# A change to a kernel

A Trainium2 kernel in raw Bass. Each change is traced through the code before it is run; then its result is given, and at the end why.

## The inputs

From the reference program:

~~~python
D_MODEL = 1024
BATCH = 1
SEQ = 1024
DEPTH = 1
PLE_DIM = 256
D_CONF = D_MODEL // 2
D_SC = D_MODEL // 2
N_GROUPS_CONF = 8
N_GROUPS_SC = 8
CONF_KERNEL = 31
SC_KERNEL = 3
FFN_KERNEL = 3
D_FF = 2816
EPS = 1e-6
W_IN_COLS = 2 * D_CONF + 3 * D_SC + 2 * D_MODEL
GRID_W = 64
CTX_LEN = 256
D_MIX = D_MODEL
D_ATTN = D_MIX // 2
D_POOL = D_MIX - D_ATTN
MLA_HEADS = 4
QK_NOPE_DIM = 128
QK_ROPE_DIM = 64
QK_HEAD_DIM = QK_NOPE_DIM + QK_ROPE_DIM
V_HEAD_DIM = D_ATTN // MLA_HEADS
Q_LORA_RANK = 256
KV_LORA_RANK = 128
ROPE_AXIS_DIM = QK_ROPE_DIM // 2
ROPE_BASE = 10000.0
POOL_WINDOWS = (2, 4, 8, 16)
POOL_GROUPS = len(POOL_WINDOWS)
POOL_GROUP_DIM = D_POOL // POOL_GROUPS
Q_BLOCK = 128
NORM_EPS = 1e-6
OFF_CQ = 0
OFF_CKV = OFF_CQ + Q_LORA_RANK
OFF_KR = OFF_CKV + KV_LORA_RANK
OFF_GA = OFF_KR + QK_ROPE_DIM
OFF_PIN = OFF_GA + D_ATTN
OFF_GP = OFF_PIN + D_POOL
D_IN_PROJ = OFF_GP + D_POOL
_drawn_inputs = setup_inputs
def setup_inputs(seed=0):
    out = dict(first_inputs(seed))
    for name, value in second_inputs(seed + 1).items():
        if name != "x":
            out[name + "_2"] = value
    return out
def setup_inputs(seed=0):
    import zlib
    import numpy as np
    out = dict(_drawn_inputs(seed))
    spreads = {}
    factors = {'b_gate': 8.0,
     'conv_a_b': 4.79,
     'ln_a_g': 3.21,
     'ln_a_b': 8.0,
     'conv_f_b': 6.214,
     'g_ple': 7.987,
     'ctx_2': 8.0,
     'c_ctx_2': 8.0,
     'b_mod_2': 5.488,
     'norm_g_2': 3.107,
     'q_lora_g_2': 8.0,
     'w_uq_2': 4.478,
     'kv_lora_g_2': 8.0,
     'q_norm_g_2': 8.0,
     'k_norm_g_2': 8.0,
     'pool_scale_2': 4.412}
    for name, (base, spread) in spreads.items():
        noise = np.random.default_rng([zlib.crc32(name.encode()), seed]).standard_normal(out[name].shape)
        drawn = base * np.exp(spread * noise) if base else spread * noise
        out[name] = __import__('jax').numpy.asarray(drawn.astype(out[name].dtype))
    for name, factor in factors.items():
        out[name] = (out[name] * factor).astype(out[name].dtype)
    return out
~~~

## The kernel

This version passes the check below. Parts that the changes do not touch are left out, as marked.

~~~python
import concourse.bass as bass
from concourse import mybir
from contextlib import ExitStack
F32 = mybir.dt.float32
F32R = mybir.dt.float32r
ALU = mybir.AluOpType
ACT = mybir.ActivationFunctionType
AX = mybir.AxisListType
P = 128
S = 1024
D = 1024
KD = D // P
# ... lines 13 to 21 left out
CTX = 256
NKEY = S + CTX
KT = NKEY // P
HEADS, NOPE, ROPE, VD = 4, 128, 64, 128
QH = NOPE + ROPE
# ... lines 27 to 32 stand in the diff
    [("conv_a_w", 124), ("conv_a_b", 4)],
    [("b_gate", 16), ("ln_a_g", 4), ("ln_a_b", 4), ("conv_b_w", 12), ("g_ffn", 8), ("conv_f_b", 22),
     ("g_ple", 8), ("g_final", 8), ("norm_g_2", 8), ("b_mod_2", 24), ("q_lora_g_2", 2),
# ... lines 36 to 38 left out
COL = {}
for _b, _bin in enumerate(ROWS):
# ... lines 41 to 44 left out
SLABS = {}
_at = 0
for _name, _n in (("glu", 2 * KC), ("short", 3 * KC), ("mix_b", 2 * KD), ("mix_a", 2 * KD), ("wo", KD),
                  ("ffn", 4), ("ffn_loop", 6 * (NCH - 1)), ("ffn_end", 2), ("w_ple", 2), ("ple", KD), ("ga", 4), ("mla_in", 4),
                  ("pin", 4), ("w_pool", 2), ("pool", 4), ("heads", HEADS), ("out", KD), ("end", 0)):
    SLABS[_name] = _at
    _at += _n
JOBS = {}
_at = 0
for _name, _n in (("x", 8), ("glu", 2 * KC), ("short", 3 * KC), ("mix_b", 2 * KD), ("mix_a", 2 * KD), ("wo", KD),
                  ("ffn", 4), ("ctx", 2), ("p", 2), ("ffn_loop", 12 * (NCH - 1)), ("ffn_end", 8),
                  ("ple", 2 * KD), ("ga", 4), ("mla_in", 6), ("pin", 4), ("pool", 8), ("heads", 0),
                  ("out", KD), ("end", 0)):
    JOBS[_name] = _at
    _at += _n
class Lin:
    def __init__(self, c, n=0, i=0):
        self.c, self.n, self.i = c, n, i
    def __add__(self, k):
        return Lin(self.c + k, self.n, self.i)
    def val(self, k=0):
        return self.c + k + self.n * self.i if self.n else self.c + k
    def half(self):
        return self.c // 2 + (self.n // 2) * self.i if self.n else self.c // 2
    @property
    def slot(self):
        assert self.n % 2 == 0
        return self.c % 2
# ... lines 73 to 75 left out
def build_program(nc, A, out, ydram):
    KB4 = 4096
    TB = 4160
    def at(name, shape, dtype, offset):
        return nc.alloc_sbuf_tensor_at(name, shape, dtype, offset=offset)
# ... lines 81 to 85 left out
    o_xbh = o_xal + 8 * KB4
    o_xbl = o_xbh + 8 * KB4
    o_r = o_xbl + 8 * KB4
    o_c = o_r + 8 * KB4
    o_t = o_c + 3648
    o_rbc = o_t + 4 * TB
# ... lines 92 to 95 left out
    XAh = at("xa_hi", [P, 8, S], F32R, o_xah)
    XAl = at("xa_lo", [P, 8, S], F32R, o_xal)
    XBh = at("xb_hi", [P, 8, S], F32R, o_xbh)
    XBl = at("xb_lo", [P, 8, S], F32R, o_xbl)
# ... lines 100 to 111 left out
    xs = at("x_scaled", [P, 2, D], F32, o_r + 3 * KB4)
    sqj = [at(f"sq_junk{k}", [P, D], F32, o_r + (5 + 2 * k) * KB4) for k in range(2)]
    rows = at("rows", [P, 3, P], F32, o_r + 6 * KB4)
    LPAD = TAPS_A - 1
    gpad = at("glu_pad", [P, KC, S + LPAD + 2], F32, o_r)
    conv = at("conv_a", [P, KC, S], F32, o_xbl)
    modw = at("w_mod", [P, 2, H], F32, o_xah + 6 * KB4)
    modw0 = [at(f"w_mod_first{k}", [P, 4, H], F32, o) for k, o in enumerate((o_xah + 2 * KB4, o_xal + 2 * KB4))]
    modacc = at("mod_acc", [P, 2, H], F32, o_xah + 7 * KB4)
    xcols = [at("x_columns_0", [P, 4, S], F32, o_xbl + 4 * KB4), at("x_columns_1", [P, 4, S], F32, o_xbh + 4 * KB4)]
# ... lines 122 to 132 left out
    wpoolh = at("w_pool_hi", [P, 4, P], F32R, o_t + 15360)
    wpooll = at("w_pool_lo", [P, 4, P], F32R, o_t + 15360 + 2048)
    ga = at("silu_gate_a", [P, HEADS, S], F32, o_xal)
    cosb = at("cosb", [ROPE, S], F32, o_xah)
# ... lines 137 to 147 stand in the diff
    U3 = at("u3", [P, NKEY], F32, o_t + 15360)
    upad = at("u_pad", [P, TB // 4], F32, o_xah)
    wA = at("win_a", [P, TB // 4], F32, o_xah + TB)
# ... lines 151 to 157 stand in the diff
    KNh = at("kn_hi", [P, NKEY], F32R, o_xbh + 12288)
    KNl = at("kn_lo", [P, NKEY], F32R, o_xbh + 17408)
    KRs = at("kr_hi_hi", [P, NKEY], F32R, o_xbh + 22528)
    KRl = at("kr_lo_lo", [P, NKEY], F32R, o_xbh + 27648)
    Vh = at("v_hi", [P, KT, 2 * VD], F32R, o_xbh + 32768)
# ... lines 163 to 169 stand in the diff
    Pr = [at(f"prob{k}", [P, NKEY], F32, o_t + KT * 2 * P * 4 + 5120 * k) for k in range(2)]
    ybuf = at("y_back", [P, 8, S], F32, o_xbh)
    yout = at("out_t", [P, 2, S], F32, o_xbl)
# ... lines 173 to 176 left out
    def sem(name):
        if name not in sems:
            sems[name] = nc.alloc_semaphore(name)
        return sems[name]
    def pair(job, a=0, b=1024, p=P):
        return PS[0:p, 1024 * job.slot + a:1024 * job.slot + b]
    def x_pair(job):
        return PS[:, ST + 1024 * job.slot:ST + 1024 * (job.slot + 1)]
    def f32(ap):
        return ap.bitcast(F32)
# ... lines 187 to 195 left out
    pair_free = [sem("pair_free0"), sem("pair_free1")]
    job_done, split_done, slab_begun = sem("job_done"), sem("split_done"), sem("slab_begun")
    def free(job):
        return pair_free[job.slot], job.half() + 1
    def settle(engine):
        engine.wait_ge(sem("consts_in"), 48)
    def sync_program(sp):
        def load(slab, dst_cols, src, first=False):
            if not first:
                sp.wait_ge(split_done, slab.val(-1))
            sp.dma_start(dst_cols, src).then_inc(raw_in[slab.slot], 16)
        def slab8(slab, w, c, first=False):
            load(slab, raw[:, slab.slot, :].rearrange("p (k n) -> p k n", n=P),
                 w[:, ds(c, P)].rearrange("(k p) n -> p k n", p=P), first)
# ... lines 210 to 213 left out
        L = Lin(SLABS["glu"])
        def x_rows(t, n, arrived):
            sp.dma_start(xn[:, t:t + n, :], A["x"][0, t * P:(t + n) * P, :].rearrange("(t p) f -> p t f", p=P)).then_inc(sem(arrived), 16)
        x_rows(0, 1, "x_in0")
        sp.dma_start(gbc[:, :], A["g_mix"][0:1, :].to_broadcast([P, D])).then_inc(sem("consts_in"), 16)
# ... lines 219 to 221 left out
        sp.wait_ge(sem("xs_ready"), 1)
        x_rows(4, 2, "x_in0")
        slab8(L + 1, w_in, 0, True)
        sp.wait_ge(sem("xs_ready"), 2)
# ... lines 226 to 235 left out
        def x_columns(u, m):
            to = xcols[u][:, m, :] if isinstance(m, int) else xcols[u][:, ds(m), :].rearrange("p o n -> p (o n)")
            sp.dma_start(to.rearrange("p (t f) -> p t f", f=P),
                         A["x"][0, :, ds(m * P + u * 4 * P, P)].rearrange("(t p) f -> p t f", p=P)).then_inc(sem(f"x_in{u}"), 16)
        for name, c, w2, a, b, off in (("mix_b", 3584, A["w_b_out"][0], 0, 3, 5), ("mix_b", 3584, A["w_b_out"][0], 3, 8, -3),
                                       ("mix_a", 2560, A["w_a_out"][0], 0, 2, 0), ("mix_a", 2560, A["w_a_out"][0], 2, 6, 0),
                                       ("mix_a", 2560, A["w_a_out"][0], 6, 8, 0)):
            if (name, a) == ("mix_a", 2):
                sp.wait_ge(job_done, JOBS["mix_a"])
# ... lines 245 to 261 left out
        sp.wait_ge(job_done, JOBS["ffn"])
        sp.dma_start(cstage[:, :, :], A["ctx_2"][0].rearrange("(t p) f -> p t f", p=P)).then_inc(sem("ctx_p_in"), 16)
        sp.dma_start(pstage[:, :, :], A["p"][0, 0].rearrange("(t p) f -> p t f", p=P)).then_inc(sem("ctx_p_in"), 16)
# ... lines 265 to 267 left out
        def mod_rows(k, g):
            sp.wait_ge(sem("mod_mac"), g * 16 + (2 * k + 15))
            sp.dma_start(modw[:, k % 2, :], A["w_mod_2"][0][k * P:(k + 1) * P, ds(g * H + H, H)]).then_inc(sem(f"modw_in{k % 2}"), 16)
# ... lines 271 to 279 left out
        L = Lin(SLABS["ffn_end"])
# ... lines 281 to 283 left out
        with sp.Fori(0, KD // 2) as q:
            for u in range(2):
                slab8(Lin(SLABS["ple"] + u, 2, q), A["w_ple_gate"][0], q * (2 * P) + u * P)
        w2 = A["w_in_2"][0]
        L = Lin(SLABS["ga"])
        for i in range(4):
            slab8(L + i, w2, OFF_GA + i * P)
        sp.wait_ge(sem("rf_bc"), 1)
        sp.dma_start(cosb[:, :], A["rope_cos"]).then_inc(sem("rope_in"), 16)
        sp.dma_start(sinb[:, :], A["rope_sin"]).then_inc(sem("rope_in"), 16)
        for m in range(8):
            sp.wait_ge(sem("y_ready"), m + 1)
            sp.dma_start(ydram[m], R[:, m, :]).then_inc(sem("y_out"), 16)
        L = Lin(SLABS["mla_in"])
# ... lines 298 to 311 stand in the diff
            src = raw[:, L.slot, :]
            load(L, src[:, 0:NOPE], w_kv[:, h * 2 * P:h * 2 * P + NOPE])
            q2 = src[:, NOPE:NOPE + 4 * P].rearrange("p (k c) -> p k c", c=2 * P)
            sp.dma_start(q2[:, :, 0:QH],
                         w_q[:, h * QH:(h + 1) * QH].rearrange("(k p) n -> p k n", p=P)).then_inc(sem(f"head_w{h % 2}"), 16)
            pairs = w_q[:, h * QH + NOPE:(h + 1) * QH].rearrange("(k p) (a u j) -> p k a u j", p=P, u=2, j=16)
            for k in range(2):
                swap = q2[:, k, QH:2 * P].rearrange("p (a u j) -> p a u j", u=2, j=16)
                for u in range(2):
                    sp.dma_start(swap[:, :, u, :], pairs[:, k, :, 1 - u, :]).then_inc(sem(f"head_w{h % 2}"), 16)
            if h % 2 == 0:
                sp.dma_start(src[:, 5 * P:7 * P].rearrange("p (g n) -> p g n", n=VD),
                             w_kv[:, h * 2 * P:(h + 2) * 2 * P].rearrange("p (g n) -> p g n", n=2 * P)[:, :, NOPE:NOPE + VD]
# ... lines 325 to 332 stand in the diff
        L = Lin(SLABS["out"])
        slab8(L, A["w_out_2"][0], 0)
        slab8(L + 1, A["w_out_2"][0], P)
        sp.wait_ge(sem("y_out"), 8 * 16)
        sp.wait_ge(sem("pv_done"), 4 * HEADS)
        for m in range(8):
            sp.dma_start(ybuf[:, m, :], ydram[m]).then_inc(sem("y_in"), 16)
        for m in range(2, 8):
            slab8(L + m, A["w_out_2"][0], m * P)
        for m in range(8):
            sp.wait_ge(sem("on_ready"), m + 1)
            sp.dma_start(out[0, :, m * P:(m + 1) * P].rearrange("(t p) f -> p t f", p=P),
                         onat[:, m % 2, :, :]).then_inc(sem(f"out_done{m % 2}"), 16)
        for k in range(2):
            sp.wait_ge(sem(f"out_done{k}"), 4 * 16)
    def pool_program(pool, n_slabs):
        def split(slab, first=False, lag=0, hi=None, lo=None, n=1024):
# ... lines 350 to 355 left out
            if not first:
                pool.wait_ge(slab_begun, slab.val(-lag))
            nc.gpsimd.tensor_tensor(small[:, 30 + slab.slot:31 + slab.slot], ones[:, 0:1], ones[:, 0:1], ALU.mult)
            nc.gpsimd.tensor_scalar(hi, src, 1.0, 0.0, ALU.mult, ALU.add).then_inc(sem("split_hi"), 1)
            pool.wait_ge(sem("split_hi"), slab.val(1))
            nc.gpsimd.tensor_tensor(lo, src, f32(hi), ALU.subtract).then_inc(split_done, 1)
# ... lines 362 to 402 left out
    def tensor_program(pe):
# ... lines 404 to 415 left out
        def gemm(job, slab, rh, rl, kts, wcol, new_slab=True, n=1024, each_k=None, waited=KD, order=None,
                 col0=0, p=P, begins=1, weights=None, between=None):
            if job.n or job.c >= 2:
                pe.wait_ge(pair_free[job.slot], job.half())
            if new_slab:
                pe.wait_ge(split_done, slab.val(1))
            cuts = [(a, min(a + H, n)) for a in range(0, n, H)]
            order = order or range(kts)
            for n_k, k in enumerate(order):
                if between is not None:
                    between(n_k)
                if each_k is not None and k < waited:
                    pe.wait_ge(each_k[0], each_k[1] + (k + 1))
                if weights is None:
                    w = slice(wcol(k), wcol(k) + P)
                    wh, wl = whi[0:p, slab.slot, w], wlo[0:p, slab.slot, w]
                else:
                    wh, wl = (x[0:p, wcol(k)[0], wcol(k)[1]] for x in weights)
                last = split_products(
                    [pair(job, a, b) for a, b in cuts], wh, wl,
                    [rh[0:p, k, col0 + a:col0 + b] for a, b in cuts],
                    [rl[0:p, k, col0 + a:col0 + b] for a, b in cuts],
                    k == order[0], k == order[-1], begins if new_slab and k == order[0] else None)
            last.then_inc(job_done, 1)
        def w8(k):
            return k * P
        def transposes(job, srcs):
            if job.n or job.c >= 2:
                pe.wait_ge(pair_free[job.slot], job.half())
            for j, src in enumerate(srcs):
                last = nc.tensor.transpose(pair(job, j * P, j * P + P), src, ident[:, :])
            last.then_inc(job_done, 1)
# ... lines 448 to 510 left out
        J, L = Lin(JOBS["mix_b"]), Lin(SLABS["mix_b"])
# ... lines 512 to 524 left out
        J, L = Lin(JOBS["mix_a"]), Lin(SLABS["mix_a"])
# ... lines 526 to 531 left out
        for m in range(KD):
# ... lines 533 to 537 left out
            gemm(Lin(JOBS["wo"] + m), Lin(SLABS["wo"] + m), XAh, XAl, KD, w8, each_k=(sem("mx_lo"), 0) if m == 0 else None)
        def ffn_down(J, L, slot, begins=1):
# ... lines 540 to 550 left out
        J, L = Lin(JOBS["ffn"]), Lin(SLABS["ffn"])
# ... lines 552 to 575 left out
        J, L = Lin(JOBS["ffn_end"]), Lin(SLABS["ffn_end"])
# ... lines 577 to 583 left out
        J, L = Lin(JOBS["ple"]), Lin(SLABS["ple"])
        gemm(J, L, XBh, XBl, KD, w8, each_k=(sem("fx_lo"), 8))
# ... lines 586 to 596 left out
        J, L = Lin(JOBS["ga"]), Lin(SLABS["ga"])
        for i in range(4):
            gemm(J + i, L + i, XBh, XBl, KD, w8, each_k=(sem("h_lo"), 0) if i == 0 else None)
        J, L = Lin(JOBS["mla_in"]), Lin(SLABS["mla_in"])
        pe.wait_ge(sem("h_lo"), 9)
        for k in range(2):
            gemm(J + 2 * k, L + k, XBh, XBl, KD, w8)
            gemm(J + (2 * k + 1), L + k, hch, hcl, KD, w8, new_slab=False, n=CTX)
        for k in range(2):
            gemm(J + (4 + k), L + (2 + k), XBh, XBl, KD, w8)
        pe.wait_ge(sem("kr_sb"), 2)
        for a in (0, H):
            last = mm(PS[0:ROPE, ST + a:ST + a + H], rotm[:, :], krT[:, a:a + H], start=True, stop=True)
        last.then_inc(sem("rot_pe"), 1)
        pe.wait_ge(sem("kr_sq"), 2)
        for t in range(KT):
            last = mm(PS[:, SC + 32 + t:SC + 33 + t], sqkr[:, t * P:(t + 1) * P], ones[0:ROPE, 0:1], start=True, stop=True)
        column_sums(sqck, KT, 0, sem("ck_sq"), 2)
        J, L = Lin(JOBS["pin"]), Lin(SLABS["pin"])
        gemm(J, L, XBh, XBl, KD, w8)
        pe.wait_ge(sem("krot_mul"), 1)
        broadcast(dgck[:, :, :], KT, 6)
        column_sums(cqs[:, 0, :], 8, 16, sem("cq_ss"), 1)
# ... lines 620 to 629 stand in the diff
            mm(out, wh, rl, start=False, stop=False)
            return f, mm(out, wl, rh, start=False, stop=final)
        def key_product(h, c):
            w = slice(0, NOPE)
            slot = Lin(SLABS["heads"] + h).slot
            k = slice(H * c, min(H * (c + 1), NKEY))
            first, last = three(PS[:, k], whi[:, slot, w], wlo[:, slot, w], CKh[:, k], CKl[:, k])
# ... lines 637 to 682 left out
        def scores(g, a, k0, k1, sums=None):
# ... lines 684 to 695 left out
            mm(o, QRs[:, q], KRs[:, k], start=False, stop=False)
            if sums is not None:
                query_sum(sums + 3)
            return mm(o, QRs[:, q], KRl[:, k], start=False, stop=True)
        def pv(g):
# ... lines 701 to 709 left out
                mm(o, Vh[:, k, v], PTh[:, k, :], start=k == 0, stop=False)
                mm(o, Vh[:, k, v], PTl[:, k, :], start=False, stop=False)
                last = mm(o, Vl[:, k, v], PTh[:, k, :], start=False, stop=k == KT - 1)
# ... lines 713 to 720 stand in the diff
            pe.wait_ge(split_done, L.val(1))
            if h:
                pe.wait_ge(sem("s_read"), 8 * h)
                turn(before, 0)
            key_product(h, 0).then_inc(sem("kn_pe"), 1)
# ... lines 726 to 731 stand in the diff
            query_product(h, 0, NOPE, 3)
            if h:
                turn(before, 3)
# ... lines 735 to 747 left out
            if h % 2 == 0:
# ... lines 749 to 751 left out
                for i in range(KT // 2):
                    for k in (2 * i, 2 * i + 1):
                        keys = slice(k * P, (k + 1) * P)
                        o = PS[:, H * (2 + i) + 2 * P * (k % 2):H * (2 + i) + 2 * P * (k % 2 + 1)]
                        mm(o, CKh[:, keys], whi[:, L.slot, wv], start=True, stop=False)
# ... lines 757 to 762 left out
            pe.wait_ge(sem("kr_lo"), 2)
# ... lines 764 to 814 left out
        J, L = Lin(JOBS["out"]), Lin(SLABS["out"])
        for m in range(9):
            if m < 8:
                gemm(J + m, L + m, XAh, XAl, KD, w8, each_k=(sem("br_lo"), 0) if m == 0 else None, waited=4,
# ... lines 819 to 827 left out
    def one(f):
        return f[0], 1
# ... lines 830 to 833 left out
    rql, rqs = small[:, 88:96], small[:, 96:104]
# ... lines 835 to 839 left out
    def scalar_program(act):
        fn = nc.scalar.activation
# ... lines 842 to 907 left out
        def gate_sigmoid(name, a, b, c0):
            with act.Fori(a, b) as m:
                J = Lin(JOBS[name], 2, m)
                act.wait_ge(job_done, J.val(1))
                act.wait_ge(pair_free[1], (J + 1).half())
                fn(T[0][:, 0:S], pair(J), ACT.Sigmoid, bias=dcol("b_gate", m + c0)).then_inc(*one(free(J)))
# ... lines 914 to 924 left out
        fn(rbc[:, :], PS[:, ST:ST + S], ACT.Copy).then_inc(sem("rbc_ready"), 1)
        for i in range(4):
            act.wait_ge(sem("ln_n"), i + 1)
            fn(conv[:, i, :], conv[:, i, :], ACT.Silu, scale=col("ln_a_g", i), bias=col("ln_a_b", i)).then_inc(sem("a_silu"), 1)
            act.wait_ge(sem("a_silu"), i + 1)
            fn(XBh[:, i, :], conv[:, i, :], ACT.Copy).then_inc(sem("branch_hi"), 1)
        gate_sigmoid("mix_b", 7, 8, 8 - 3)
        gate_sigmoid("mix_a", 0, 8, 0)
        for m in range(8):
            act.wait_ge(sem("mix_done"), m + 1)
            if m == 0:
                act.wait_ge(job_done, JOBS["wo"])
            fn(XAh[:, m, :], R[:, m, :], ACT.Copy).then_inc(sem("mx_hi"), 1)
        with act.Fori(0, KD // 2) as q:
            for u in range(2):
# ... lines 940 to 943 left out
                fn(T[0][:, 0:S], PS[:, ST:ST + S], ACT.Copy).then_inc(sem("xt_sb"), 1)
                act.wait_ge(pair_free[u], (J + 0).half() + 1)
                fn(tile(XBh, m), tile(R, m), ACT.Copy, scale=dcol("g_ffn", m)).then_inc(sem("fx_hi"), 1)
# ... lines 947 to 960 left out
        fn(rbc[:, :], PS[:, ST:ST + S], ACT.Copy).then_inc(sem("rbc_ready"), 1)
        def ffn_chunk(n, slot):
            for k in range(2):
# ... lines 964 to 966 left out
                fn(XAh[:, 2 * slot + k, :], T[3][:, 0:S], ACT.Copy).then_inc(sem("f_hi"), 1)
        ffn_chunk(0, 0)
        for t in range(2):
            J = Lin(JOBS["ctx"] + t)
            act.wait_ge(job_done, J.val(1))
            fn(ctxT[:, :, t * P:(t + 1) * P], pair(J).rearrange("p (m n) -> p m n", n=P), ACT.Copy).then_inc(*one(free(J)))
        for k in range(2):
            J = Lin(JOBS["p"] + k)
            act.wait_ge(job_done, J.val(1))
            fn(XAh[:, 4 + k, :], pair(J), ACT.Copy).then_inc(sem("pt_hi"), 1)
# ... lines 977 to 981 left out
        for m in range(KD):
            act.wait_ge(*free(Lin(JOBS["ffn_end"] + m)))
            fn(XBh[:, m, :], R[:, m, :], ACT.Copy, scale=col("g_ple", m)).then_inc(sem("fx_hi"), 1)
# ... lines 985 to 990 left out
        fn(rbc[:, :], PS[:, ST:ST + S], ACT.Copy).then_inc(sem("rbc_ready"), 1)
# ... lines 992 to 1002 left out
        fn(rbc[:, :], PS[:, ST:ST + S], ACT.Copy).then_inc(sem("rh_bc"), 1)
        act.wait_ge(sem("bc_pe"), 5)
        fn(T[3][:, 0:S], PS[:, ST:ST + S], ACT.Copy).then_inc(sem("rf_bc"), 1)
        for m in range(8):
# ... lines 1007 to 1011 left out
            fn(XBh[:, m, :], T[2][:, 0:S], ACT.Copy).then_inc(sem("h_hi"), 1)
# ... lines 1013 to 1015 left out
        fn(hch[:, :, :], ctxT[:, :, :], ACT.Copy).then_inc(sem("h_hi"), 1)
        for i in range(4):
            J = Lin(JOBS["ga"] + i)
            act.wait_ge(job_done, J.val(1))
            fn(ga[:, i, :], pair(J), ACT.Silu).then_inc(*one(free(J)))
        J = Lin(JOBS["mla_in"])
        for k, (j, a, b) in enumerate(((J, 0, S), (J + 1, S, NKEY))):
            act.wait_ge(job_done, j.val(1))
            if k == 0:
                act.wait_ge(sem("y_ready"), 8)
            fn(sqck[:, a:b], pair(j, 0, b - a), ACT.Square).then_inc(sem("ck_sq"), 1)
            fn(ckvT[:, a:b], pair(j, 0, b - a), ACT.Copy).then_inc(*one(free(j)))
        for k, (j, a, b) in enumerate(((J + 2, 0, S), (J + 3, S, NKEY))):
            act.wait_ge(job_done, j.val(1))
            fn(sqkr[:, a:b], pair(j, 0, b - a, ROPE), ACT.Square).then_inc(sem("kr_sq"), 1)
            fn(krT[:, a:b], pair(j, 0, b - a, ROPE), ACT.Copy, scale=col("k_norm_g_2", 1, ROPE)).then_inc(sem("kr_sb"), 1)
        for k in range(2):
            j = J + (4 + k)
            act.wait_ge(job_done, j.val(1))
            fn(cqs[:, k, :], pair(j), ACT.Square).then_inc(sem("cq_sq"), 1)
            if k == 0:
                act.wait_ge(sem("y_out"), 8 * 16)
            fn(CQh[:, k, :], pair(j), ACT.Copy, scale=col("q_lora_g_2", k)).then_inc(sem("cq_hi"), 1)
# ... lines 1039 to 1073 stand in the diff
                act.wait_ge(sem("pv_done"), g)
            act.wait_ge(sem("pt_pe"), 6 * g + j + 1)
            o = H * (5 + j % 2)
            fn(PTh[:, k0:k1, P * a:P * (a + 1)], PS[:, o:o + (k1 - k0) * P].rearrange("p (t n) -> p t n", n=P),
               ACT.Copy).then_inc(sem("pt_hi_"), 1)
# ... lines 1079 to 1083 left out
        for h in range(HEADS):
            before = 4 * h - 1
            for c in range(3):
                if h:
                    turned_hi(before, c)
                k = slice(H * c, min(H * (c + 1), NKEY))
                act.wait_ge(sem("kn_pe"), 3 * h + c + 1)
                fn(KNh[:, k], PS[:, k], ACT.Copy, scale=col("k_norm_g_2", 0)).then_inc(sem("kn_hi"), 1)
            for c in range(3):
                k = slice(H * c, min(H * (c + 1), NKEY))
                act.wait_ge(sem("kn_lo"), 3 * h + c + 1)
# ... lines 1095 to 1100 stand in the diff
                turned_hi(before, 4)
            act.wait_ge(sem("nope_pe"), 2 * h + 1)
            fn(QNh[:, 0:H], PS[:, 0:H], ACT.Copy, scale=col("q_norm_g_2", 0)).then_inc(sem("qn_hi"), 1)
            if h:
# ... lines 1105 to 1110 stand in the diff
            fn(QRs[0:ROPE, :], qwork[0:ROPE, :], ACT.Copy).then_inc(sem("qr_hi"), 1)
            act.wait_ge(sem("k_var"), h + 1)
            fn(ksd, kvar, ACT.Sqrt, scale=1.0 / QH, bias=eps_col).then_inc(sem("k_sd"), 1)
            act.wait_ge(sem("qn_lo"), 2 * h + 2)
            fn(sqk[:, H:S], PS[:, H:S], ACT.Square).then_inc(sem("qn_sq"), 1)
            if h % 2 == 0:
                for i in range(KT // 2):
                    act.wait_ge(sem("v_pe"), 5 * (h // 2) + i + 1)
                    fn(Vh[:, 2 * i:2 * i + 2, :], PS[:, H * (2 + i):H * (3 + i)].rearrange("p (t n) -> p t n", t=2),
                       ACT.Copy).then_inc(sem("v_hi"), 1)
            for j, (k0, k1) in enumerate(((0, 4), (4, 8), (8, 10))):
# ... lines 1122 to 1125 left out
                fn(rkbc[:, k0 * P:k1 * P], PS[:, o:o + (k1 - k0) * P], ACT.Copy).then_inc(sem("kbc_read"), 1)
# ... lines 1127 to 1140 left out
        for h in range(HEADS):
            fn(XAh[:, h, :], ga[:, h, :], ACT.Copy).then_inc(sem("br_hi"), 1)
        for m in range(8):
# ... lines 1144 to 1146 left out
            fn(onat[:, m % 2, :, :].rearrange("p t n -> p (t n)"), PS[:, ST:ST + S], ACT.Copy).then_inc(sem("on_ready"), 1)
    def vector_program(dve):
        tt, ts, stt = nc.vector.tensor_tensor, nc.vector.tensor_scalar, nc.vector.scalar_tensor_tensor
# ... lines 1150 to 1154 left out
        def rstd(n, width, cols, count, roots, dg=None, dcount=None, at_col=0, to=None):
            dve.wait_ge(sem("cols_pe"), cols)
            ts(var[:, 0:n], PS[:, SC + at_col:SC + at_col + n], 1.0 / width, EPS, ALU.mult, ALU.add).then_inc(sem("var"), 1)
            dve.wait_ge(sem("sd"), count)
            to = rcp[:, 0:n] if to is None else to
            nc.vector.reciprocal(to, sd[:, 0:n]).then_inc(sem("rcp"), 1)
            dve.wait_ge(sem("rcp"), roots)
            if dg is not None:
                diagonals(dg, n, to)
# ... lines 1164 to 1177 left out
        for t in range(9):
            if t < 8:
                dve.wait_ge(sem("row_rcp"), t + 1)
                if t >= 2:
                    dve.wait_ge(job_done, t - 1)
# ... lines 1183 to 1185 left out
            if t >= 1:
                J = Lin(JOBS["x"] + t - 1)
                dve.wait_ge(sem("x_hi"), t)
                tt(XAl[:, :, (t - 1) * P:t * P], x_pair(J).rearrange("p (m n) -> p m n", n=P),
                   f32(XAh[:, :, (t - 1) * P:t * P]), ALU.subtract).then_inc(*one(free(J)))
# ... lines 1191 to 1206 left out
        def read_mod(g):
            dve.wait_ge(sem("mod_pe"), g + 1)
            if isinstance(g, int):
                to, bias = mod_sb[:, 4 * g:4 * g + 4, :], tab[:, COL["b_mod_2"] + 4 * g:COL["b_mod_2"] + 4 * g + 4]
            else:
                to, bias = mod_sb[:, ds(g * 4, 4), :], tab[:, ds(g * 4 + COL["b_mod_2"], 4)]
# ... lines 1213 to 1222 left out
        def glu_product(i):
            J = Lin(JOBS["glu"], 2, i)
            dve.wait_ge(*free(J))
            dve.wait_ge(job_done, J.val(2))
            tt(tile(gpad, i, LPAD, LPAD + S), pair(J + 1), T[0][:, 0:S], ALU.mult).then_inc(*one(free(J + 1)))
# ... lines 1228 to 1376 left out
        def down(J, q, u):
            for m in range(8):
                dve.wait_ge(job_done, J.val(m + 1))
                tt(R[:, m, :], pair(J + m), R[:, m, :], ALU.add).then_inc(*one(free(J + m)))
# ... lines 1381 to 1390 left out
        for k in range(2):
            J = Lin(JOBS["p"] + k)
            dve.wait_ge(sem("pt_hi"), k + 1)
            tt(XAl[:, 4 + k, :], pair(J), f32(XAh[:, 4 + k, :]), ALU.subtract).then_inc(*one(free(J)))
# ... lines 1395 to 1408 left out
        for m in range(KD + 1):
            if m < KD:
                J = Lin(JOBS["ffn_end"] + m)
                dve.wait_ge(job_done, J.val(1))
                tt(R[:, m, :], pair(J), R[:, m, :], ALU.add).then_inc(*one(free(J)))
            if m >= 1:
                dve.wait_ge(sem("fx_hi"), 8 + m)
                stt(XBl[:, m - 1, :], R[:, m - 1, :], col("g_ple", m - 1), f32(XBh[:, m - 1, :]), ALU.mult, ALU.subtract).then_inc(sem("fx_lo"), 1)
# ... lines 1417 to 1426 left out
        with dve.Fori(0, KD) as m:
            J = Lin(JOBS["ple"], 2, m)
            dve.wait_ge(job_done, J.val(1))
            tt(T[0][:, 0:S], pair(J), rbc[:, :], ALU.mult).then_inc(*one(free(J)))
            dve.wait_ge(job_done, J.val(2))
            dve.wait_ge(sem("pg_sig"), m + 1)
            tt(T[2][:, 0:S], pair(J + 1), T[1][:, 0:S], ALU.mult).then_inc(*one(free(J + 1)))
# ... lines 1434 to 1445 left out
        rstd(8, D, 5, 4, 4, to=rf)
# ... lines 1447 to 1463 left out
        for m in range(9):
# ... lines 1465 to 1468 left out
            if m >= 1:
                dve.wait_ge(sem("h_hi"), m)
                tt(XBl[:, m - 1, :], T[2][:, 0:S], f32(XBh[:, m - 1, :]), ALU.subtract).then_inc(sem("h_lo"), 1)
        dve.wait_ge(sem("h_hi"), 9)
        tt(hcl[:, :, :], ctxT[:, :, :], f32(hch[:, :, :]), ALU.subtract).then_inc(sem("h_lo"), 1)
# ... lines 1474 to 1478 left out
        after_all(*one(free(Lin(JOBS["mla_in"] + 3))))
# ... lines 1480 to 1482 left out
        tt(U3[0:ROPE, 0:S], PS[0:ROPE, ST:ST + S], sinb[:, :], ALU.mult).then_inc(sem("krot_mul"), 1)
        tt(krot[:, 0:S], krT[:, 0:S], cosb[:, :], ALU.mult).then_inc(sem("krot_done"), 1)
        nc.vector.tensor_copy(krot[:, S:NKEY], krT[:, S:NKEY]).then_inc(sem("krot_done"), 1)
        dve.wait_ge(sem("krot_mul"), 1)
        dve.wait_ge(sem("krot_done"), 2)
        tt(krot[:, 0:S], krot[:, 0:S], U3[0:ROPE, 0:S], ALU.add).then_inc(sem("krot_done"), 1)
        for k in range(2):
            J = Lin(JOBS["mla_in"] + 4 + k)
            dve.wait_ge(sem("cq_hi"), k + 1)
            stt(CQl[:, k, :], pair(J), col("q_lora_g_2", k), f32(CQh[:, k, :]), ALU.mult, ALU.subtract).then_inc(sem("cq_lo"), 1)
            after_all(*one(free(J)))
# ... lines 1494 to 1497 left out
        rstd(KT, 128, 6, 6, 5, dgck[:, :, :])
        dve.wait_ge(sem("bc_pe"), 6)
        stt(ckvT[:, :], ckvT[:, :], col("kv_lora_g_2", 0), PS[:, ST:ST + NKEY], ALU.mult, ALU.mult).then_inc(sem("ck_f"), 1)
        dve.wait_ge(sem("ck_hi"), 1)
        tt(CKl[:, :], ckvT[:, :], f32(CKh[:, :]), ALU.subtract).then_inc(sem("ck_lo"), 1)
        for x in (upad, wA, wB):
# ... lines 1504 to 1511 stand in the diff
                dst = wA if s % 2 == 0 else wB
                sh = 1 << s
                ln -= sh
                if s:
                    dve.wait_ge(sem("win"), n[0])
# ... lines 1517 to 1555 stand in the diff
            dve.wait_ge(sem("pt_hi_"), 6 * g + j + 1)
            o = H * (5 + j % 2)
            cols = slice(P * a, P * (a + 1))
            tt(PTl[:, k0:k1, cols], PS[:, o:o + (k1 - k0) * P].rearrange("p (t n) -> p t n", n=P),
               f32(PTh[:, k0:k1, cols]), ALU.subtract).then_inc(sem("pt_lo"), 1)
        def maxima(g, a):
# ... lines 1562 to 1565 left out
            nc.vector.tensor_tensor_reduce(out=Pr[a][:, :], in0=PS[:, NKEY * a:NKEY * (a + 1)], in1=rkbc[:, :], scale=1.0,
# ... lines 1567 to 1579 left out
        for h in range(HEADS):
            before = 4 * h - 1
            def key_lo(c):
                k = slice(H * c, min(H * (c + 1), NKEY))
                dve.wait_ge(sem("kn_hi"), 3 * h + c + 1)
                stt(KNl[:, k], PS[:, k], col("k_norm_g_2", 0), f32(KNh[:, k]), ALU.mult, ALU.subtract).then_inc(sem("kn_lo"), 1)
            def query_lo(c):
                q = slice(H * c, H * (c + 1))
                dve.wait_ge(sem("qn_hi"), 2 * h + c + 1)
                stt(QNl[:, q], PS[:, q], col("q_norm_g_2", 0), f32(QNh[:, q]), ALU.mult, ALU.subtract).then_inc(sem("qn_lo"), 1)
# ... lines 1590 to 1600 left out
            if h == 0:
                dve.wait_ge(sem("rope_in"), 48)
                ts(csq[:, :], csq[:, :], col("q_norm_g_2", 1), None, ALU.mult).then_inc(sem("cs_set"), 1)
                dve.wait_ge(sem("cs_set"), 1)
            dve.wait_ge(sem("qr_sq"), h + 1)
            tt(qwork[0:ROPE, :], PS[ROPE:P, 3 * H:5 * H], csq[ROPE:P, :], ALU.mult).then_inc(sem("qr_a"), 1)
# ... lines 1607 to 1612 stand in the diff
            if h:
                turned_lo(before, 5)
# ... lines 1615 to 1618 left out
            tt(QRs[ROPE:P, :], qwork[0:ROPE, :], f32(QRs[0:ROPE, :]), ALU.subtract).then_inc(sem("qr_lo"), 1)
# ... lines 1620 to 1623 left out
            if h % 2 == 0:
                for i in range(KT // 2):
                    dve.wait_ge(sem("v_hi"), 5 * (h // 2) + i + 1)
                    tt(Vl[:, 2 * i:2 * i + 2, :], PS[:, H * (2 + i):H * (3 + i)].rearrange("p (t n) -> p t n", t=2),
                       f32(Vh[:, 2 * i:2 * i + 2, :]), ALU.subtract).then_inc(sem("v_lo"), 1)
            dve.wait_ge(sem("qsum_pe"), h + 1)
            tt(tmp8, PS[:, SC + 272:SC + 280], rql, ALU.mult).then_inc(sem("qf"), 1)
            dve.wait_ge(sem("qf"), h * 4 + 1)
            tt(tmp8, tmp8, rql, ALU.mult).then_inc(sem("qf"), 1)
# ... lines 1633 to 1637 left out
            stt(rqs, tmp8, SCALE, rql, ALU.mult, ALU.mult).then_inc(sem("qf"), 1)
# ... lines 1639 to 1660 left out
        for h in range(HEADS):
            dve.wait_ge(sem("br_hi"), h + 1)
            tt(XAl[:, h, :], ga[:, h, :], f32(XAh[:, h, :]), ALU.subtract).then_inc(sem("br_lo"), 1)
        for m in range(8):
            J = Lin(JOBS["out"] + m)
            dve.wait_ge(job_done, J.val(1))
# ... lines 1667 to 1670 left out
            stt(yout[:, m % 2, :], pair(J), mod_sb[:, 16 + m, 0:1], ybuf[:, m, :], ALU.mult, ALU.add).then_inc(sem("yo_ready"), 1)
# ... lines 1672 to 1714 left out
def kernel(**inputs):
# ... lines 1716 to 1720 left out
    for name, a in [(n, inputs[n]) for n in _NAMES] + list(shape_constants().items()):
        a = np.ascontiguousarray(a)
        arrays[f"in_{name}"] = a
        A[name] = nc.dram_tensor(f"in_{name}", a.shape, mybir.dt.from_np(a.dtype), kind="ExternalInput").ap()
# ... lines 1725 to 1729 left out
~~~

## The check

Each version is built for the chip and then run in the instruction-level simulator with its race detector on. The run must end, and the outputs must be finite and agree with the reference within bounds. A version can fail by a data race, a semaphore race, a deadlock, NaN or inf, wrong values, a read of memory that it has not written, or a refusal by the build. The simulator fills memory that was never written with NaN and refuses most reads of bytes that still belong to an earlier tile.

## Change 1, to the kernel above

~~~diff
--- before.py
+++ after.py
@@ -27,6 +27,7 @@
 EPS = 1e-6
 SCALE = QH ** -0.5
 WINDOWS = (2, 4, 8, 16)
+GROUPS = (3, 2, 1, 0)
 IN2 = 1984
 OFF_CKV, OFF_KR, OFF_GA, OFF_PIN, OFF_GP = 256, 384, 448, 960, 1472
 ROWS = [
@@ -137,11 +138,11 @@
     sinb = at("sinb", [ROPE, S], F32, o_xah + KB4)
     sqck = at("sq_ckv", [P, NKEY], F32, o_xah + 2 * KB4)
     dgck = at("diag_ckv", [P, KT, P], F32, o_xah + 2 * KB4)
-    CKh = at("ck_hi", [P, NKEY], F32R, o_r)
-    CKl = at("ck_lo", [P, NKEY], F32R, o_r + 5120)
-    CQh = at("cq_hi", [P, 2, S], F32R, o_r + 10240)
-    CQl = at("cq_lo", [P, 2, S], F32R, o_r + 18432)
-    krot = at("k_rot", [ROPE, NKEY], F32, o_r + 26624)
+    CKh = at("ck_hi", [P, NKEY], F32R, o_r + 1024)
+    CKl = at("ck_lo", [P, NKEY], F32R, o_r + 6144)
+    CQh = at("cq_hi", [P, 2, S], F32R, o_r + 11264)
+    CQl = at("cq_lo", [P, 2, S], F32R, o_r + 19456)
+    krot = at("k_rot", [ROPE, NKEY], F32, o_r + 27648)
     ckvT = at("ckv_t", [P, NKEY], F32, o_t)
     krT = at("kr_t", [ROPE, NKEY], F32, o_t + 5120)
     sqkr = at("sq_kr", [ROPE, NKEY], F32, o_t + 10240)
@@ -151,7 +152,7 @@
     wB = at("win_b", [P, TB // 4], F32, o_xah + 2 * TB)
     inv = at("inv_cnt", [P, S], F32, o_t + 5120)
     pl = at("pooled", [P, S], F32, o_t)
-    sgp = at("silu_gate_p", [P, S], F32, o_t + 5120)
+    sgp = at("silu_gate_p", [P, S], F32, o_t + 9216)
     QNh = at("qn_hi", [P, S], F32R, o_xbh)
     QNl = at("qn_lo", [P, S], F32R, o_xbh + 4096)
     QRs = at("qr_hi_lo", [P, S], F32R, o_xbh + 8192)
@@ -163,7 +164,7 @@
     Vl = at("v_lo", [P, KT, 2 * VD], F32R, o_xbh + 43008)
     sqk = at("sq_head", [P, NKEY], F32, o_xbh + 53248)
     qwork = at("q_rope_work", [P, S], F32, o_xbh + 58368)
-    csq = at("cos_sin_q", [P, S], F32, o_r + 26624)
+    csq = at("cos_sin_q", [P, S], F32, o_xbh + 62464)
     PTh = at("pt_hi", [P, KT, 2 * P], F32R, o_xah)
     rkbc = at("k_scale_bc", [P, NKEY], F32, o_xah + KT * 2 * P * 4)
     PTl = at("pt_lo", [P, KT, 2 * P], F32R, o_t)
@@ -298,14 +299,14 @@
         for k, c in enumerate((OFF_CKV, OFF_KR, 0, P)):
             slab8(L + k, w2, c)
         L = Lin(SLABS["pin"])
-        for gq in range(4):
-            slab8(L + gq, w2, OFF_PIN + gq * P)
+        for n, gq in enumerate(GROUPS):
+            slab8(L + n, w2, OFF_PIN + gq * P)
         for u in range(2):
             slab = Lin(SLABS["w_pool"] + u)
             load(slab, raw[:, slab.slot, 0:2 * P].rearrange("p (g n) -> p g n", n=P),
                  A["w_pool_2"][0, 2 * u:2 * u + 2].rearrange("g p n -> p g n"))
-        for gq in range(4):
-            slab8(Lin(SLABS["pool"] + gq), w2, OFF_GP + gq * P)
+        for n, gq in enumerate(GROUPS):
+            slab8(Lin(SLABS["pool"] + n), w2, OFF_GP + gq * P)
         w_kv, w_q = A["w_ukv_2"][0], A["w_uq_2"][0]
         def head_slab(h):
             L = Lin(SLABS["heads"] + h)
@@ -325,8 +326,7 @@
                              ).then_inc(sem(f"head_w{h % 2}"), 16)
         head_slab(0)
         head_slab(1)
-        sp.wait_ge(sem("kr_hi"), 2)
-        sp.wait_ge(sem("kr_lo"), 1)
+        sp.wait_ge(job_done, JOBS["pool"] + 7)
         sp.dma_start(csq[:, :], A["rope_q"]).then_inc(sem("rope_in"), 16)
         head_slab(2)
         head_slab(3)
@@ -620,10 +620,10 @@
         for gq in range(1, 4):
             gemm(J + gq, L + gq, XBh, XBl, KD, w8, begins=3 if gq == 2 else 1)
         J, L = Lin(JOBS["pool"]), Lin(SLABS["pool"])
-        for gq in range(4):
-            gemm(J + 2 * gq, L + gq, XBh, XBl, KD, w8)
-            pe.wait_ge(sem("pool_lo"), gq + 1)
-            gemm(J + (2 * gq + 1), None, XAh[:, 4 + gq:5 + gq, :], XAl[:, 4 + gq:5 + gq, :], 1,
+        for n, gq in enumerate(GROUPS):
+            gemm(J + 2 * n, L + n, XBh, XBl, KD, w8)
+            pe.wait_ge(sem("pool_lo"), n + 1)
+            gemm(J + (2 * n + 1), None, XAh[:, 4 + gq:5 + gq, :], XAl[:, 4 + gq:5 + gq, :], 1,
                  lambda k: (gq, slice(0, P)), new_slab=False, weights=(wpoolh, wpooll))
         def three(out, wh, wl, rh, rl, first=True, final=True):
             f = mm(out, wh, rh, start=first, stop=False)
@@ -713,8 +713,7 @@
             last.then_inc(sem("pv_done"), 1)
         pe.wait_ge(sem("ck_lo"), 1)
         pe.wait_ge(sem("cq_lo"), 2)
-        for s in range(2):
-            pe.wait_ge(pair_free[s], JOBS["heads"] // 2)
+        pe.wait_ge(pair_free[0], JOBS["heads"] // 2)
         for h in range(HEADS):
             L = Lin(SLABS["heads"] + h)
             before = 4 * h - 1
@@ -726,6 +725,8 @@
             key_product(h, 1).then_inc(sem("kn_pe"), 1)
             if h:
                 turn(before, 1)
+            if h == 0:
+                pe.wait_ge(pair_free[1], JOBS["heads"] // 2)
             key_product(h, 2).then_inc(sem("kn_pe"), 1)
             if h:
                 turn(before, 2)
@@ -1039,35 +1040,32 @@
         root(KT, 6)
         act.wait_ge(sem("ck_f"), 1)
         fn(CKh[:, :], ckvT[:, :], ACT.Copy).then_inc(sem("ck_hi"), 1)
-        for gq in range(4):
-            J = Lin(JOBS["pin"] + gq)
-            if gq == 0:
+        def gate_silu(n):
+            J = Lin(JOBS["pool"] + 2 * n)
+            act.wait_ge(job_done, J.val(1))
+            if n >= 1:
+                act.wait_ge(sem("pool_ready"), 4 + n)
+            fn(sgp[:, :], pair(J), ACT.Silu).then_inc(*one(free(J)))
+        def pool_high(n):
+            act.wait_ge(sem("pool_ready"), n + 1)
+            fn(XAh[:, 4 + GROUPS[n % 4], :], pl[:, :], ACT.Copy).then_inc(sem("pool_hi"), 1)
+        for n, gq in enumerate(GROUPS):
+            J = Lin(JOBS["pin"] + n)
+            if n == 0:
                 act.wait_ge(sem("krot_done"), 3)
                 act.wait_ge(sem("pads2_zero"), 3)
             else:
-                act.wait_ge(sem("pool_ready"), gq)
+                act.wait_ge(sem("pool_ready"), n)
             act.dma_start(inv[:, :], A["inv_cnt"][gq:gq + 1, :].to_broadcast([P, S])).then_inc(sem("inv_in"), 16)
             act.wait_ge(job_done, J.val(1))
             fn(upad[:, 8:8 + S], pair(J), ACT.Copy).then_inc(*one(free(J)))
-            act.wait_ge(sem("pool_ready"), gq + 1)
-            if gq == 0:
+            if n == 0:
                 act.wait_ge(sem("cols_pe"), 7)
-            fn(XAh[:, 4 + gq, :], pl[:, :], ACT.Copy).then_inc(sem("pool_hi"), 1)
-            if gq == 0:
                 root(8, 7)
-        for gq in range(4):
-            J = Lin(JOBS["pool"] + 2 * gq)
-            act.wait_ge(job_done, J.val(1))
-            if gq >= 1:
-                act.wait_ge(sem("pool_ready"), 4 + gq)
-            fn(sgp[:, :], pair(J), ACT.Silu).then_inc(*one(free(J)))
-            act.wait_ge(sem("pool_ready"), 4 + gq + 1)
-            fn(XAh[:, 4 + gq, :], pl[:, :], ACT.Copy).then_inc(sem("pool_hi"), 1)
-        act.wait_ge(sem("pool_lo"), 8)
-        for v in range(2):
-            fn(KRs[ROPE * v:ROPE * (v + 1), :], krot[:, :], ACT.Copy).then_inc(sem("kr_hi"), 1)
-        act.wait_ge(sem("kr_lo"), 1)
-        fn(KRl[ROPE:P, :], f32(KRl[0:ROPE, :]), ACT.Copy).then_inc(sem("kr_lo"), 1)
+            pool_high(n)
+        for n in range(4):
+            gate_silu(n)
+            pool_high(4 + n)
         def turned_hi(g, j):
             a, k0, k1 = ((0, 0, 4), (0, 4, 8), (0, 8, 10), (1, 0, 4), (1, 4, 8), (1, 8, 10))[j]
             if j == 0 and g >= 1:
@@ -1095,6 +1093,9 @@
                 fn(sqk[:, k], PS[:, k], ACT.Square).then_inc(sem("kn_sq"), 1)
             if h:
                 turned_hi(before, 3)
+            else:
+                for v in range(2):
+                    fn(KRs[ROPE * v:ROPE * (v + 1), :], krot[:, :], ACT.Copy).then_inc(sem("kr_hi"), 1)
             act.wait_ge(sem("rope_pe"), h + 1)
             fn(qwork[ROPE:P, :], PS[0:ROPE, 3 * H:5 * H], ACT.Square).then_inc(sem("qr_sq"), 1)
             if h:
@@ -1105,6 +1106,9 @@
                 turned_hi(before, 5)
             act.wait_ge(sem("qn_lo"), 2 * h + 1)
             fn(sqk[:, 0:H], PS[:, 0:H], ACT.Square).then_inc(sem("qn_sq"), 1)
+            if h == 0:
+                act.wait_ge(sem("kr_lo"), 1)
+                fn(KRl[ROPE:P, :], f32(KRl[0:ROPE, :]), ACT.Copy).then_inc(sem("kr_lo"), 1)
             act.wait_ge(sem("nope_pe"), 2 * h + 2)
             fn(QNh[:, H:S], PS[:, H:S], ACT.Copy, scale=col("q_norm_g_2", 0)).then_inc(sem("qn_hi"), 1)
             act.wait_ge(sem("qr_f"), h + 1)
@@ -1504,8 +1508,8 @@
             nc.vector.memset(x[:, :], 0.0).then_inc(sem("pads2_zero"), 1)
         dve.wait_ge(sem("pads2_zero"), 3)
         n = [0]
-        for gq in range(4):
-            J = Lin(JOBS["pin"] + gq)
+        for at_n, gq in enumerate(GROUPS):
+            J = Lin(JOBS["pin"] + at_n)
             dve.wait_ge(*free(J))
             src, ln = upad, TB // 4
             for s in range(gq + 1):
@@ -1517,39 +1521,34 @@
                 tt(dst[:, 0:ln], src[:, 0:ln], src[:, sh:sh + ln], ALU.add).then_inc(sem("win"), 1)
                 n[0] += 1
                 src = dst
+                if at_n == 0 and s == 1:
+                    rstd(8, 256, 7, 7, 6, at_col=16, to=rql)
             w = WINDOWS[gq]
             dve.wait_ge(sem("win"), n[0])
-            dve.wait_ge(sem("inv_in"), 16 * (gq + 1))
-            if gq >= 1:
-                dve.wait_ge(sem("pool_lo"), gq)
-                dve.wait_ge(sem("pool_hi"), gq)
+            dve.wait_ge(sem("inv_in"), 16 * (at_n + 1))
+            if at_n >= 1:
+                dve.wait_ge(sem("pool_lo"), at_n)
+                dve.wait_ge(sem("pool_hi"), at_n)
             else:
                 dve.wait_ge(sem("ck_lo"), 1)
             a = 8 - w // 2
             tt(pl[:, :], src[:, a:a + S], inv[:, :], ALU.mult).then_inc(sem("pl_mul"), 1)
-            dve.wait_ge(sem("pl_mul"), gq + 1)
+            dve.wait_ge(sem("pl_mul"), at_n + 1)
             tt(pl[:, :], pl[:, :], upad[:, 8:8 + S], ALU.subtract).then_inc(sem("pool_ready"), 1)
-            dve.wait_ge(sem("pool_hi"), gq + 1)
+            dve.wait_ge(sem("pool_hi"), at_n + 1)
             tt(XAl[:, 4 + gq, :], pl[:, :], f32(XAh[:, 4 + gq, :]), ALU.subtract).then_inc(sem("pool_lo"), 1)
-            if gq == 0:
-                rstd(8, 256, 7, 7, 6, at_col=16, to=rql)
-        for gq in range(4):
-            J = Lin(JOBS["pool"] + 2 * gq)
+        for at_n, gq in enumerate(GROUPS):
+            J = Lin(JOBS["pool"] + 2 * at_n)
             dve.wait_ge(job_done, J.val(2))
             dve.wait_ge(*free(J))
-            if gq == 0:
-                dve.wait_ge(sem("pool_lo"), 4)
-            else:
-                dve.wait_ge(sem("pool_lo"), 4 + gq)
+            dve.wait_ge(sem("pool_lo"), 4 + at_n)
             stt(pl[:, :], pair(J + 1), col("pool_scale_2", gq), sgp[:, :], ALU.mult, ALU.mult).then_inc(sem("pool_ready"), 1)
             after_all(*one(free(J + 1)))
-            dve.wait_ge(sem("pool_hi"), 4 + gq + 1)
+            dve.wait_ge(sem("pool_hi"), 4 + at_n + 1)
             tt(XAl[:, 4 + gq, :], pl[:, :], f32(XAh[:, 4 + gq, :]), ALU.subtract).then_inc(sem("pool_lo"), 1)
         nc.vector.memset(eps_col, EPS).then_inc(sem("eps_set"), 1)
         nc.vector.memset(lower[0:ROPE, :], 0.0).then_inc(sem("eps_set"), 1)
         nc.vector.memset(lower[ROPE:P, :], 1.0).then_inc(sem("eps_set"), 1)
-        dve.wait_ge(sem("kr_hi"), 2)
-        tt(KRl[0:ROPE, :], krot[:, :], f32(KRs[0:ROPE, :]), ALU.subtract).then_inc(sem("kr_lo"), 1)
         dve.wait_ge(sem("krc_in"), 1)
         def turned_lo(g, j):
             a, k0, k1 = ((0, 0, 4), (0, 4, 8), (0, 8, 10), (1, 0, 4), (1, 4, 8), (1, 8, 10))[j]
@@ -1607,6 +1606,9 @@
             if h:
                 turned_lo(before, 4)
             tt(PS[0:ROPE, 3 * H:5 * H], PS[0:ROPE, 3 * H:5 * H], csq[0:ROPE, :], ALU.mult).then_inc(sem("qr_a"), 1)
+            if h == 0:
+                dve.wait_ge(sem("kr_hi"), 2)
+                tt(KRl[0:ROPE, :], krot[:, :], f32(KRs[0:ROPE, :]), ALU.subtract).then_inc(sem("kr_lo"), 1)
             query_lo(0)
             dve.wait_ge(sem("qr_a"), 2 * h + 2)
             tt(qwork[0:ROPE, :], PS[0:ROPE, 3 * H:5 * H], qwork[0:ROPE, :], ALU.add).then_inc(sem("qr_f"), 1)
~~~

### Trace

1. The diff, in order:
 - New `GROUPS = (3, 2, 1, 0)`.
 - CKh, CKl, CQh, CQl and krot each move up 1024 bytes in `o_r`.
 - sgp moves to `o_t + 9216`, csq to `o_xbh + 62464`.
 - SP loads the pin and pool slabs in GROUPS order. The csq DMA waits on `job_done` instead of `kr_hi`/`kr_lo`.
 - PE pool jobs follow GROUPS. The `pair_free[1]` wait moves to just before key_product(0, 2).
 - ACT gains helpers `gate_silu` and `pool_high`. `root(8, 7)` comes before the first pool_high. The KRs and KRl copies move into head 0, and the `pool_lo` 8 wait goes.
 - DVE window loops are reordered, rstd moves inside the first window chain, and KRl's subtraction moves into head 0.

2. Addresses in `o_r` (32768 bytes). CKh is 1024..6144, CKl 6144..11264, CQh 11264..19456, CQl 19456..27648, krot 27648..32768. krot ends exactly at `o_c`. In `o_xbh`, Vl ends at 43008+10240=53248, sqk at 58368, qwork at 62464, and csq runs 62464..66560. Since xbh and xbl total 65536, csq's last 1024 bytes are `o_r` 0..1024, just below CKh. The pieces abut without overlap.

3. Does the csq DMA overwrite live data? Its bytes are the tail of XBl[7] and the head of R[0]. XBl's last readers are the pool gate gemms, jobs pool+0, +2, +4 and +6. Job pool+6 raises `job_done` to pool+7, the value in `sp.wait_ge(job_done, JOBS["pool"] + 7)`, attached to the last matmul. The Trainium skill's TensorE page says matmuls start and complete in program order, so every XBl read is over.
 R[0] is read by the y DMA. ACT waits `y_out` 128 before CQh, its later copies feed `pool_hi`, then `pool_lo`, which PE awaits before job pool+1, hence before pool+6. Ordered. The old `kr_hi`/`kr_lo` waits protected krot from csq; the two no longer share bytes.

4. Does krot's new place meet an unfinished y read? It touches R[6] and R[7], the same slabs as the old range 26624..31744. The DVE waits before krot's first write are in left-out lines; nothing printed there changes, and the set of R slabs is equal. CQh is guarded by the printed `y_out` wait, CQl by `cq_hi`, and CKh follows on ACT.

5. sgp at 9216..13312 covers krT's last 1024 bytes and sqkr's first 3072. krT is last read by the krot multiply and the copy of columns S..NKEY; ACT waits `krot_done` 3 first, which needs all three increments. PE reads sqkr before pin job 0, and ACT waits that job. inv (5120..9216) now only abuts sgp. Later, Pr[0] (10240..15360) and PTl (0..10240) overwrite sgp on DVE; DVE's wait on `pool_hi` 8 follows ACT's wait on `pool_ready` 8, which the last sgp read raises. Closed.

6. Window chain by hand, buffers of 1040 floats.
 - at_n 0, gq 3: upad to wA, wA to wB, wB to wA, wA to wB; lengths 1039, 1037, 1033, 1025. a = 0, so 1024 columns are read of 1025. `win` is waited at 4.
 - at_n 1, gq 2: s=0 writes wA, whose last reader was the fourth step, already waited. s=1 writes wB, last read by the pl multiply, waited by `pl_mul` 1. It ends in wA.
 - at_n 2, gq 1: s=0 writes wA, last read by the multiply counted in `pl_mul` 2. wB's reader was covered by `win`.
 - at_n 3, gq 0: wA only; a = 7 needs column 1031 of 1039.
 upad is refilled only after `pool_ready` n, after both of its DVE uses; pads at its ends stay zero. inv's DMA has the same wait, and `inv_in` is awaited at 16, 32, 48, 64 with the row chosen by gq.

7. Can rstd inside the chain deadlock? DVE stops after s=1 for `cols_pe` 7. PE issues pin job 0, the broadcast, then those column sums, none needing a later DVE result in printed lines. ACT copies upad (which let DVE start), waits `cols_pe` 7, enters root(8, 7), which needs the var that DVE produces before it waits `sd` 7. ACT no longer waits `pool_ready` 1 before root, which is what makes the early rstd satisfiable. No cycle. rstd uses its own small columns, and `win` 2 is awaited on the next step.

8. Pool order. SP slab n, ACT pin n, DVE at_n and PE n all map to GROUPS[n]. PE waits `pool_lo` n+1, then reads XAh[4+gq], XAl[4+gq] and weight gq: for n=0 that is group 3, the one written first. n=3 is group 0 after `pool_lo` 4. Both w_pool slabs precede every pool slab in the split order. The second pass overwrites XAh[4+gq] after `pool_ready` 5+n, itself after `job_done` J.val(2), so the matmul reading it has finished. `col("pool_scale_2", gq)` agrees. pl is rewritten after `pool_hi` and `pool_lo` of the previous user.

9. PE starts heads with only slot 0 free. Every JOBS size is even, so pool+6 has slot 0, freed by ACT's Silu, and pool+7 slot 1, freed by DVE. key_product(0, 0) and (0, 1) write columns 0..1023, banks 0 and 1. c=2 writes 1024..1279, bank 2, after the moved `pair_free[1]` wait. Bank 3 queries come later still. No bank is shared with DVE's late read.

10. The KR handoff. ACT writes KRs over XBh[5..6] after it has seen job pool+6 done; krot is complete by `krot_done` 3. `kr_hi` 2 precedes ACT's `rope_pe` wait. DVE waits `qr_sq` 1, then `kr_hi` 2, writes KRl[0:64] with both inputs at partition 0, raises `kr_lo` 1, then does query_lo(0) on `qn_hi` 1. ACT produces `qn_hi` 1, waits `qn_lo` 1, then `kr_lo` 1, copies the upper half and raises 2. ACT needs only earlier DVE work at each stop, so no loop. PE keeps `pe.wait_ge(sem("kr_lo"), 2)` ahead of scores. The two increments are ordered by ACT's wait.

11. The removed `pool_lo` 8 wait on ACT: DVE's last subtraction may still read pl and XAh[4] while ACT goes into head 0. ACT's writes there are KNh, sqk, KRs, qwork, none in `o_t` or XAh. PTh is first written at h=1 and lies at `o_xah` 0..10240, below XAh[4] at 16384. eps_col is read after `k_var`. The DVE wait on `krc_in` has a producer in left-out lines; no printed change feeds it.

12. Weighing: no step leaves an open access. The riskiest is the csq DMA into XBl[7] and the first 1024 bytes of `o_r`; the `job_done` pool+7 wait and the 1024-byte shift close it. The forecast is a pass, with the remaining doubt in the unseen waits around krot and `krc_in`.

Verdict before the run: it passes the check (chance of passing: 86 in 100).

### Result

The version passed the check. It also gave the right result on a Trainium2 chip.

## Why change 1 passed

A near version failed with a data race:

~~~text
RaceCondition: Single-core race (core 0)
WRITE(silu_gate_p_115) without proper synchronization with prior op READ(w_pool_hi_94) which is PE instruction #7116, but this WRITE is only synchronized with PE instructions through #7112.
Prior Instruction I-6242 :  PE Matmult out=[dt.float32@ps_set+1536:[[4096, 128], [1, 512]]] in=[dt.float32r@xa_lo_53_set+7680:[[8192, 128], [1, 512]], dt.float32r@w_pool_hi_94_set+384:[[512, 128], [1, 128]]] start_tensor_calc=False stop_tensor_calc=False tile_size=(128, 128) tile_position=(0, 0) 
[cut]
~~~

From that version to this one:

~~~diff
--- before.py
+++ after.py
@@ -153,5 +153,5 @@
     inv = at("inv_cnt", [P, S], F32, o_t + 5120)
     pl = at("pooled", [P, S], F32, o_t)
-    sgp = at("silu_gate_p", [P, S], F32, o_rbc)
+    sgp = at("silu_gate_p", [P, S], F32, o_t + 9216)
     QNh = at("qn_hi", [P, S], F32R, o_xbh)
     QNl = at("qn_lo", [P, S], F32R, o_xbh + 4096)
~~~

The easiest place to break is the new home of `sgp`, because `gate_silu(0)` waits only for the first gate gemm. Its wait, `act.wait_ge(job_done, J.val(1))`, covers job pool+0. The next PE job, pool+1, still reads `wpoolh` and `wpooll`.

The line that keeps this right is `sgp = at("silu_gate_p", [P, S], F32, o_t + 9216)`. It gives bytes 9216 to 13312 of `o_t`, below `wpoolh` (15360 to 17408) and `wpooll` (17408 to 19456). The old users there, `krT` and `sqkr`, are dead: ACT has waited for `krot_done` 3 and for pin job 0, which PE issues after its `sqkr` reads.

In the near version `o_rbc` is `o_t` + 4 × 4160 = 16640, so `sgp` covers 16640 to 20736, over group 3 of `wpoolh` (16896 to 17408) and all of `wpooll`. The message's matmul reads `w_pool_hi` at element 384 and `xa_lo` at 7680, which is group 3's product, pool+1 at n = 0. The unsynchronised write is likely `gate_silu(0)`; the message does not name its instruction.

The rule comes from code and message: ACT's wait must cover the last PE reader of the bytes it writes.

The trace in hindsight. Steps 3 and 5 carry the pass. Step 5 places `sgp` at 9216 to 13312 but never tests the pool weights from 15360, the neighbours that the near version hit.

Step 11 is false twice. "ACT's writes there are KNh, sqk, KRs, qwork, none in `o_t` or XAh": the list is not complete, and among others ACT also writes `rkbc` in the head loop, at `o_xah` 10240 to 15360, still below `XAh[4]` at 16384, and `Pr`, which is in `o_t`, from 10240 on, above `pl`. "PTh is first written at h=1": at h = 1 `before` is 3, and DVE's `pt_hi_` wait is 19 at j = 0, so 18 `PTh` copies come earlier.

Steps 4, 7 and 8 lean partly on left-out waits, `root` and the split order. The run settles the doubts about `krot` and `krc_in`.

To carry over. When a scratch buffer moves into a shared region, add up its byte range against every live neighbour, matmul weights included, and check that the writer's wait covers the last job reading those bytes, not just the job that feeds the write.
